# A change to a kernel

A Trainium2 kernel in raw Bass. Each change is traced through the code before it is run; then its result is given, and at the end why.

## The inputs

From the reference program:

~~~python
D_MODEL = 1024
BATCH = 1
SEQ = 512
DEPTH = 2
HEAD_DIM = 64
N_TOK_HEADS = 12
N_KV_HEADS = 3
GQA_GROUP = N_TOK_HEADS // N_KV_HEADS
N_MEM_HEADS = 4
N_MEM = 256
Q_W = N_TOK_HEADS * HEAD_DIM
KV_W = N_KV_HEADS * HEAD_DIM
QM_W = N_MEM_HEADS * HEAD_DIM
IN_W = Q_W + 2 * KV_W + QM_W
MIX_WIDTH = Q_W + QM_W
D_FF = -(-8 * D_MODEL // (3 * 256)) * 256
N_MIXERS = 3
BLOCK = 128
A_RADIUS = 128
C_GROUPS = ((128, 1), (512, 4), (2048, 16))
ROPE_THETA = 500000.0
ROPE_DIMS = HEAD_DIM // 4
AXIAL_THETA = 10000.0
GRID_W = 64
EPS = 1e-6
N_A = (DEPTH + 2) // N_MIXERS
N_B = (DEPTH + 1) // N_MIXERS
ATTN_SCALE = HEAD_DIM ** -0.5
DEPTH_2 = 1
RW_HEADS = 8
RW_HEAD_DIM = 64
RW_DIM = RW_HEADS * RW_HEAD_DIM
W_LORA = 64
A_LORA = 64
G_LORA = 128
GN_EPS = 64e-5
MLA_HEADS = 8
QK_NOPE = 64
QK_ROPE = 32
V_HEAD = 64
Q_LORA = 384
KV_LORA = 256
ROPE_THETA_2 = 10000.0
Q_BLOCK = 128
N_GROUPS = 4
EXPERTS_PER_GROUP = 8
N_EXPERTS = N_GROUPS * EXPERTS_PER_GROUP
TOP_K = 2
D_EXPERT = 256
def setup_inputs(seed=0):
    out = dict(first_inputs(seed))
    for name, value in second_inputs(seed + 1).items():
        if name != "x":
            out[name + "_2"] = value
    return out
def setup_inputs(seed=0):
    import zlib
    import numpy as np
    out = dict(_drawn_inputs(seed))
    spreads = {}
    factors = {'mem_norm_g': 2.865,
     'attn_sink': 8.0,
     'qk_norm_g': 7.762,
     'g_ffn_post': 2.87,
     'mix_norm_g_2': 5.446,
     'rw_w_up_2': 27.824,
     'rw_a0_2': 5.454,
     'rw_k_k_2': 24.824,
     'rw_k_a_2': 3.383,
     'rw_gn_w_2': 46.59,
     'rw_gn_b_2': 55.077,
     'mla_g_qa_2': 8.0,
     'mla_g_kva_2': 7.623,
     'ffn_norm_g_2': 14.521,
     'moe_b_group_2': 38.606,
     'moe_b_router_2': 44.701,
     'final_norm_g_2': 7.788}
    for name, (base, spread) in spreads.items():
        noise = np.random.default_rng([zlib.crc32(name.encode()), seed]).standard_normal(out[name].shape)
        drawn = base * np.exp(spread * noise) if base else spread * noise
        out[name] = __import__('jax').numpy.asarray(drawn.astype(out[name].dtype))
    for name, factor in factors.items():
        out[name] = (out[name] * factor).astype(out[name].dtype)
    return out
~~~

## The kernel

This version passes the check below. Parts that the changes do not touch are left out, as marked.

~~~python
from contextlib import ExitStack, nullcontext
import numpy as np
import concourse.bass as bass
from concourse import mybir
F32 = mybir.dt.float32
I32 = mybir.dt.int32
F32R = mybir.dt.float32r
U32 = mybir.dt.uint32
ALU = mybir.AluOpType
ACT = mybir.ActivationFunctionType
AX = mybir.AxisListType.X
P = 128
NT = 4
# ... lines 14 to 21 left out
CONST = {}
# ... lines 23 to 50 left out
    up = lambda n: (s // (2 * n) == t // (2 * n)) & (s % (2 * n) < n) & (t % (2 * n) >= n)
# ... lines 52 to 86 left out
    last = None
# ... lines 88 to 91 left out
    def up(self, *name):
        self.n += self.step
        self.at[name] = self.n
        self.by.last = (self.sem, self.n)
        return self.sem, self.step
# ... lines 97 to 99 left out
def build(nc, I, out, hn_scr, y_scr, x_scr, consts):
    with ExitStack() as ctx:
# ... lines 102 to 105 left out
        pe, vec, act, pool, queue = [Order() for _ in range(5)]
# ... lines 107 to 110 left out
        def place(name, col, n, dt=F32):
            assert 0 <= col and col + n <= AR_N, (name, col, n)
            if dt == F32:
                return arena[:, col:col + n]
            return nc.alloc_sbuf_tensor_at(name, [P, n], dt, offset=arena_at + 4 * col)[:, :]
# ... lines 116 to 121 left out
        X = i4(Xf)
# ... lines 123 to 126 left out
        C = place("C", top, NCONST)
        k_ = lambda n: C[:, CONST[n][0]:CONST[n][1]]
        ident = k_("ident")
# ... lines 130 to 137 left out
        st = place("st", st0, 900)
# ... lines 139 to 164 left out
        seat, freed = {}, [None] * 8
# ... lines 166 to 168 left out
        allb, mainb, sideb = Turn(range(8)), Turn(range(6)), Turn((6, 7))
        def bank(e, key, by, step, of=allb):
            b = of.ids[of.n % len(of.ids)]
            of.n += 1
            if freed[b] is not None:
                e.wait_ge(*freed[b][0][freed[b][1]])
            freed[b] = (by, step)
            seat[key if isinstance(key, tuple) else (key,)] = b
            return ps[b]
        held = lambda *key: ps[seat.get(key, 0) if Mark.counting else seat[key]]
        def mm(e, o, l, r, start, stop):
            return e.matmul(o, l, r, start=start, stop=stop, skip_group_check=True)
# ... lines 181 to 228 left out
        ZJ, MISCJ, CQJ, CKJ, QUJ, KVJ = (46, 47, 49, 50), 48, 51, 52, 53, 54
# ... lines 230 to 235 left out
        slot_done = {}
# ... lines 237 to 253 left out
        NORMS = dict(
# ... lines 255 to 258 left out
        NS = {tag: (small(4), small(4)) for tag in NORMS}
        p_norm, v_norm = mark("norm_turned", pe), mark("norm_step", vec)
        a_norm, g_pow = mark("norm_squared", act), mark("root_taken", pool)
        def a_norm_tile(e, tag, i):
            src, nt, D_, scr, g, dst = NORMS[tag]
# ... lines 264 to 268 left out
        def v_norm_tile(e, tag, i):
            src, nt, D_, scr, g, dst = NORMS[tag]
            ms, rs = [a[:, i:i + 1] for a in NS[tag]]
            e.wait_ge(*a_norm[tag, i])
            e.tensor_scalar(ms, ms, eps6, None, ALU.add).then_inc(*v_norm.up(tag, "ms", i))
# ... lines 274 to 281 left out
        def p_norm_tile(e, tag, i):
            src, nt, D_, scr, g, dst = NORMS[tag]
# ... lines 284 to 369 left out
        TM = place("TM", U0 + 9728, 1024)
# ... lines 371 to 429 left out
        def v_head_norm(e, i):
            H = QKV[:, i, 0:960].rearrange("p (h d) -> p h d", d=64)
            sq = PBf[:, 0:960].rearrange("p (h d) -> p h d", d=64)
            ms, rs = TM[:, 0:15], TM[:, 16:31]
# ... lines 434 to 456 left out
        def a_head_root(e, i):
            ms = TM[:, 0:15]
# ... lines 459 to 490 left out
        def p_scores(e, u):
            for h in range(4):
                by = (v_att, ("max", u["name"], h)) if u["mask"] is not None else (a_att, ("exp", u["name"], h))
                bk = bank(e, ("s", u["name"], h), *by)
                pairs = u["qk"](h)
# ... lines 496 to 637 left out
        def p_attention(e, l, names):
            us = [unit(*n) for n in names]
# ... lines 640 to 658 left out
        def v_attention(e, l, names, olds=None):
            us = [unit(*n) for n in names]
# ... lines 661 to 675 left out
        def a_attention(e, l, names):
            us = [unit(*n) for n in names]
# ... lines 678 to 720 left out
            e.tensor_tensor(HT[:, 4 * q:4 * q + 4, i * P:(i + 1) * P], k4(held(tag, "T", i, q)),
                            g[:, 4 * q:4 * q + 4].unsqueeze(2).broadcast_to((P, 4, P)), ALU.mult).then_inc(
                *v_post.up(*tag, "out", i, q))
# ... lines 724 to 807 left out
        def p_gate_up(e, l):
            hh = (k3(T16r), k3(HTr))
# ... lines 810 to 829 left out
                    e.scalar_tensor_tensor(TMPG[q], TMPG[q], 1.0, held("gu", l, c, q, 0), ALU.add, ALU.mult).then_inc(
                        *v_gu.up("t1", l, c, q))
                    e.wait_ge(*p_gu[l, c, q, 1])
                    e.wait_ge(*vec.last)
                    e.scalar_tensor_tensor(FT(2 * c + q), TMPG[q], 0.5, held("gu", l, c, q, 1), ALU.mult, ALU.mult).then_inc(
                        *v_gu.up("t2", l, c, q))
# ... lines 836 to 918 left out
        ZH, ZL = both("ZH", U0 + 7168, 4096), both("ZL", U0 + 11264, 4096)
        Z = k3(at("Z", 0, 7168))
# ... lines 921 to 923 left out
        def p_columns(e):
            first = p_rows(e, 0)
            hh = (k3(ZH[1]), k3(ZL[1]))
# ... lines 927 to 945 left out
        def v_columns(e):
# ... lines 947 to 961 left out
            for s4, (c0, nc_) in enumerate(ZC):
# ... lines 963 to 974 left out
                if s4 == 0:
                    e.wait_ge(*a_z["tanh", 13])
                    e.tensor_scalar(Z[:, 13, :], Z[:, 13, :], 0.5, 0.5, ALU.mult, ALU.add).then_inc(*v_z.up("g"))
            for _ in first:
                pass
        def a_columns(e):
            first = a_rows(e, 0)
            for q in range(4):
                c = slice(1024 * q, 1024 * q + 1024)
                e.wait_ge(*v_half["zh", q])
                e.activation(ZH[1][:, c], ZH[0][:, c], ACT.Copy).then_inc(*a_half.up("zh", q))
            seen = 0
            for s4, (c0, nc_) in enumerate(ZC):
                for q in range(nc_):
# ... lines 989 to 997 left out
                    e.activation(ZI[:, c % 2, 1:513], held("z", c), ACT.Copy).then_inc(*a_z.up("zi", c))
# ... lines 999 to 1001 left out
                if s4 == 0:
                    e.wait_ge(*v_z["z", 13])
                    e.activation(Z[0:64, 12, :], Z[0:64, 12, :], ACT.Tanh).then_inc(*a_z.up("tanh", 12))
                    e.activation(Z[:, 13, :], Z[:, 13, :], ACT.Tanh, scale=0.5).then_inc(*a_z.up("tanh", 13))
            for _ in first:
                pass
        zorder = [c0 + q for c0, nc_ in ZC for q in range(nc_)]
        before_c = {c: [d for d in zorder[:x] if d % 2 == c % 2][-1] for x, c in enumerate(zorder) if x >= 2}
        p_rw, v_rw, a_rw, g_rw = [mark(n, o) for n, o in (
            ("rw_bank", pe), ("rw_step", vec), ("rw_moved", act), ("rw_mask", pool))]
        v4 = lambda ap: ap.rearrange("p (m n) -> p m n", m=4)
        i8 = lambda ap: ap.rearrange("p (i n) -> p i n", i=8)
        by_half = lambda ap, cc: ap.rearrange("p (m c n) -> p m c n", c=2, n=64)[:, :, cc, :]
        SETS = []
        for q, base_ in enumerate((place("SET0", 0, 2560), at("SET1", 7168, 2560))):
            SETS.append((v4(base_[:, 0:1024]), base_[:, 1024:1536], base_[:, 1536:2048], base_[:, 2048:2560], small(8)))
        y_, yc, q_ = [place(n, 2560 + 512 * q, 512) for q, n in enumerate(("yv", "yc", "yq"))]
        o_ = [9728]
# ... lines 1020 to 1029 stand in the diff
        LEVELS = (2, 4, 8, 16, 32)
        misc = slot(MISCJ)
        wu, au, gu = misc[0:64, 0:512], misc[64:128, 0:512], misc[:, 512:1024]
# ... lines 1033 to 1038 stand in the diff
            loaded(e, MISCJ)
            e.wait_ge(*v_z["g"])
            bk = bank(e, ("w", j), a_rw, ("w", j), sideb)
            mm(e, bk, wu[:, cs], Z[0:64, 12, :], True, True).then_inc(*p_rw.up("w", j))
            bk = bank(e, ("a", j), a_rw, ("a", j), sideb)
            mm(e, bk, au[:, cs], Z[64:128, 12, :], True, True).then_inc(*p_rw.up("a", j))
# ... lines 1045 to 1049 left out
            bk = bank(e, ("kk", j), v_rw, ("kkmax", j), sideb)
            mm(e, bk, k_("bones"), D_[3], True, True).then_inc(*p_rw.up("kk", j))
            for _ in range(8):
                yield
            e.wait_ge(*v_rw["rk", j])
            bk = bank(e, ("bon", j), v_rw, ("ready", j), sideb)
            mm(e, bk, k_("bones"), T1, True, True).then_inc(*p_rw.up("bon", j))
            yield
        def a_rows(e, j):
            js, BON = slice(j, j + 1), SETS[j % 2][3]
# ... lines 1060 to 1062 left out
            e.activation(T0, held("w", j), ACT.Tanh, bias=w0h[:, js], scale=0.5).then_inc(*a_rw.up("w", j))
            e.wait_ge(*p_rw["a", j])
            e.activation(T4, held("a", j), ACT.Tanh, bias=a0h[:, js], scale=0.5).then_inc(*a_rw.up("a", j))
            yield
            yield
            e.wait_ge(*v_rw["scan", j])
            e.activation(T2, T1, ACT.Exp).then_inc(*a_rw.up("up", j))
            e.activation(T3, T1, ACT.Exp, scale=-1.0).then_inc(*a_rw.up("down", j))
            e.wait_ge(*v_rw["shift", j])
            e.activation(T0, T0, ACT.Exp).then_inc(*a_rw.up("e0", j))
# ... lines 1073 to 1076 left out
            e.activation(BON, BON, ACT.Sqrt).then_inc(*a_rw.up("kk", j))
            for _ in range(8):
                yield
        def v_rows(e, j):
            ARt, KH, BH, BON, Wc = SETS[j % 2]
            r_, k0_, v_ = Z[:, j, :], Z[:, 4 + j, :], Z[:, 8 + j, :]
            js = slice(j, j + 1)
            yield
            e.wait_ge(*a_rw["w", j])
            e.tensor_scalar(T0, T0, C1, C1, ALU.mult, ALU.add).then_inc(*v_rw.up("w", j))
            e.wait_ge(*vec.last)
            e.tensor_tensor_scan(T1, k_("keep"), T0, 0.0, ALU.mult, ALU.add).then_inc(*v_rw.up("scan", j))
# ... lines 1089 to 1092 left out
            e.wait_ge(*a_rw["a", j])
# ... lines 1094 to 1096 left out
            e.tensor_tensor(BON, T5, T5, ALU.mult).then_inc(*v_rw.up("kk2", j))
# ... lines 1098 to 1100 left out
            e.tensor_scalar(BON, held("kk", j), 1e-24, None, ALU.max).then_inc(*v_rw.up("kkmax", j))
            yield
            yield
            e.wait_ge(*a_rw["kk", j])
            e.reciprocal(BON, BON).then_inc(*v_rw.up("kkr", j))
            yield
            e.wait_ge(*vec.last)
            e.tensor_tensor(T5, T5, BON, ALU.mult).then_inc(*v_rw.up("kkn", j))
            e.wait_ge(*a_rw["e0", j])
            e.wait_ge(*vec.last)
            e.scalar_tensor_tensor(ARt[:, :, 0:128], v4(T0), -1.0, v4(T5), ALU.mult, ALU.mult).then_inc(*v_rw.up("at", j))
            yield
            e.tensor_tensor(ARt[:, :, 128:256], v4(T2), v4(r_), ALU.mult).then_inc(*v_rw.up("rt", j))
# ... lines 1114 to 1121 left out
            e.tensor_tensor(KH, T0, T3, ALU.mult).then_inc(*v_rw.up("kh", j))
            e.tensor_tensor(BH, T5, T3, ALU.mult).then_inc(*v_rw.up("bh", j))
            yield
            e.tensor_copy(Wc, T2.rearrange("p (c n) -> p c n", n=64)[:, :, 63]).then_inc(*v_rw.up("wc", j))
            e.scalar_tensor_tensor(T1, r_, gcol("rw_r_k_2")[:, js], T0, ALU.mult, ALU.mult).then_inc(*v_rw.up("rk", j))
# ... lines 1127 to 1134 stand in the diff
            yield
            e.wait_ge(*v_rw["sq", j])
            bk = bank(e, ("var", j), v_rw, ("var", j), sideb)
# ... lines 1138 to 1145 stand in the diff
            yield
            e.wait_ge(*v_rw["var", j])
            e.activation(q_, q_, ACT.Sqrt).then_inc(*a_rw.up("dev", j))
            for _ in range(4):
                yield
        def v_group_norm(e, j):
            BON, js = SETS[j % 2][3], slice(j, j + 1)
            yield
            e.wait_ge(*p_rw["mean", j])
            e.tensor_tensor(yc, y_, held("mean", j), ALU.subtract).then_inc(*v_rw.up("yc", j))
            e.wait_ge(*vec.last)
            e.tensor_tensor(q_, yc, yc, ALU.mult).then_inc(*v_rw.up("sq", j))
            yield
            e.wait_ge(*p_rw["var", j])
            e.tensor_scalar(q_, held("var", j), 64e-5, None, ALU.add).then_inc(*v_rw.up("var", j))
            yield
            yield
            e.wait_ge(*a_rw["dev", j])
            e.reciprocal(q_, q_).then_inc(*v_rw.up("rdev", j))
            yield
            e.wait_ge(*vec.last)
            e.tensor_tensor(yc, yc, q_, ALU.mult).then_inc(*v_rw.up("yn", j))
            e.wait_ge(*vec.last)
            e.tensor_scalar(yc, yc, gcol("rw_gn_w_2")[:, js], gcol("rw_gn_b_2")[:, js], ALU.mult, ALU.add).then_inc(
                *v_rw.up("yw", j))
            yield
            e.wait_ge(*vec.last)
            e.tensor_tensor(yc, yc, BON, ALU.add).then_inc(*v_rw.up("yb", j))
# ... lines 1174 to 1197 stand in the diff
                for m in range(4):
                    t = tr(e, bk[:, m * P:(m + 1) * P], src(m))
                t.then_inc(*p_rw.up("T", j, x))
            yield
            bk = bank(e, ("us", j), a_rw, ("us", j), mainb)
            e.wait_ge(*v_rw["gm", j, 7])
            e.wait_ge(*a_rw["T", j, 0])
            for it in range(8):
# ... lines 1206 to 1211 stand in the diff
                for q in range(2):
                    bk = bank(e, ("t1", j, lv, q), a_rw, ("t1", j, lv, q), mainb)
                    e.wait_ge(*(v_rw["x", j, lv - 1, 2 * q + 1] if lv else v_rw["x0", j, q]))
                    for r in range(4):
# ... lines 1216 to 1222 stand in the diff
                    for r in range(2):
                        it = 2 * q + r
                        if n < 32:
# ... lines 1226 to 1267 stand in the diff
                for hh in range(2):
                    hs = slice(64 * hh, 64 * hh + 64)
                    t = mm(e, bk[hs, 0:64], Fm[hs, c * 64:c * 64 + 64], Sst[hs, c * 64:c * 64 + 64], True, True)
                t.then_inc(*p_rw.up("st", j, c))
# ... lines 1272 to 1289 stand in the diff
                    e.wait_ge(*v_rw["gm", j, 7])
                if lv >= 2:
                    e.wait_ge(*p_rw["t1", j, lv - 2, 1])
                elif j:
# ... lines 1294 to 1389 stand in the diff
        QS = at("QS", 8832, 3072).rearrange("p (i h d) -> p i h d", i=4, h=8)
        QTh, KTh = [at(n, c, 2048).rearrange("p (h t) -> p h t", h=4) for n, c in (("QTh", 11904), ("KTh", 13952))]
        VV = at("VV", 22016, 2048).rearrange("p (i h d) -> p i h d", i=4, h=8)
        TMP = at("TMP", 26112, 512)
        GX = both("GX", 0, 4096)
        YR = Z[:, 0:4, :]
        posf = small(4)
# ... lines 1397 to 1403 stand in the diff
                for i in range(NT):
                    bk = bank(e, (name, i), even(i), (name, i))
# ... lines 1406 to 1411 stand in the diff
                    p_norm_tile(e, tag, i)
            loaded(e, QUJ)
            w = slot_w(768, 0, 3)(slot(QUJ))
            e.wait_ge(*v_norm["qd", "out", 3, 0])
            for i in range(NT):
                for h in range(2):
                    bk = bank(e, ("qu", i, h), even(h), ("qu", i, h))
                    for k in range(3):
                        t = mm(e, bk[:, 0:384], QDT[:, k, i * P:(i + 1) * P], w[:, k, 384 * h:384 * h + 384], k == 0, k == 2)
                    t.then_inc(*p_la.up("qu", i, h))
            slot_done[QUJ] = (p_la, ("qu", 3, 1))
            loaded(e, KVJ)
            w = slot_w(1024, 0, 2)(slot(KVJ))
            e.wait_ge(*v_norm["kd", "out", 3, 0])
            for i in range(NT):
                for h in range(2):
                    bk = bank(e, ("kv", i, h), a_la, ("v", i, h))
                    for k in range(2):
                        t = mm(e, bk, KDT[:, k, i * P:(i + 1) * P], w[:, k, 512 * h:512 * h + 512], k == 0, k == 1)
                    t.then_inc(*p_la.up("kv", i, h))
            slot_done[KVJ] = (p_la, ("kv", 3, 1))
            for g in range(2):
                for s, src in ((0, QS), (1, KF)):
                    for h in range(4):
                        bk = bank(e, ("hT", g, s, h), even(h), ("hT", g, s, h))
                        e.wait_ge(*v_la["kf"])
                        for i in range(4):
                            t = tr(e, bk[0:96, i * P:(i + 1) * P], src[:, i, 4 * g + h, :])
                        t.then_inc(*p_la.up("hT", g, s, h))
# ... lines 1441 to 1454 stand in the diff
                    if tag == "kd":
                        e.wait_ge(*p_norm["qd", i, 0])
                    a_norm_tile(e, tag, i)
            for i in range(NT):
                e.wait_ge(*p_la["qu", i, 0])
                e.activation(QS[:, i, 0:4, :], held("qu", i, 0)[:, 0:384].rearrange("p (h d) -> p h d", h=4),
                             ACT.Copy).then_inc(*a_la.up("qu", i, 0))
            for i in range(NT):
                for h in range(2):
                    e.wait_ge(*p_la["kv", i, h])
                    b4 = held("kv", i, h).rearrange("p (h d) -> p h d", h=4)
                    e.activation(KF[:, i, 4 * h:4 * h + 4, 0:64], b4[:, :, 0:64], ACT.Copy).then_inc(*a_la.up("k", i, h))
                    e.activation(VV[:, i, 4 * h:4 * h + 4, :], b4[:, :, 64:128], ACT.Copy).then_inc(*a_la.up("v", i, h))
            for q in range(4):
                a_split(e, GX, chunk(1024 * q), "gx", q)
            for g in range(2):
                for s, dst in ((0, QTh), (1, KTh)):
                    for h in (0, 2):
                        e.wait_ge(*p_la["hT", g, s, h])
# ... lines 1474 to 1480 stand in the diff
                return v_la.up(name)
            e.wait_ge(*d_small["all"])
            e.wait_ge(*a_rw["e0", 3])
# ... lines 1484 to 1486 left out
            e.tensor_tensor(a3(ang), posf.unsqueeze(2).broadcast_to((P, 4, 16)), k_("invf").unsqueeze(1).broadcast_to((P, 4, 16)),
# ... lines 1488 to 1506 left out
            e.tensor_tensor(nn, nn, ang, ALU.max).then_inc(*mk)
# ... lines 1508 to 1516 stand in the diff
            for i in range(NT):
                e.wait_ge(*p_la["qu", i, 1])
                e.tensor_copy(QS[:, i, 4:8, :], held("qu", i, 1)[:, 0:384].rearrange("p (h d) -> p h d", h=4)).then_inc(
                    *v_la.up("qu", i, 1))
            e.wait_ge(*p_la["ck", 3])
# ... lines 1522 to 1524 left out
            cb = lambda ap, h: a3(ap).unsqueeze(2).broadcast_to((P, 4, h, 16))
            qv = lambda ap: ap.rearrange("p (i h c) -> p i h c", i=4, h=8)
            e.wait_ge(*a_la["v", 3, 1])
            v_rotate(e, v_la, QS[:, :, :, 64:80], QS[:, :, :, 80:96], QS[:, :, :, 64:80], QS[:, :, :, 80:96],
                     cb(cosm, 8), cb(sinm, 8), qv(HL[1][:, 0:512]), qv(HL[0][:, 0:512]), "rope", "q")
            v_rotate(e, v_la, CK[:, :, 256:272], CK[:, :, 272:288], CK[:, :, 256:272], CK[:, :, 272:288],
                     a3(cosm), a3(sinm), a3(TMP[:, 320:384]), a3(TMP[:, 384:448]), "rope", "k")
            e.wait_ge(*vec.last)
            e.tensor_copy(KF[:, :, :, 64:96], CK[:, :, 256:288].unsqueeze(2).broadcast_to((P, 4, 8, 32))).then_inc(*v_la.up("kf"))
            for g in range(2):
                for s, dst in ((0, QTh), (1, KTh)):
                    for h in (1, 3):
                        e.wait_ge(*p_la["hT", g, s, h])
                        e.tensor_copy(dst[0:96, h, :], held("hT", g, s, h)[0:96, :]).then_inc(*v_la.up("hT", g, s, h))
# ... lines 1539 to 1545 left out
        def p_branches(e):
            hh = (k3(GX[1]), k3(HTr))
            e.wait_ge(*v_rw["yr", 3])
# ... lines 1549 to 1611 left out
        def v_hn_turn(e, i):
            fng = gcol("ffn_norm_g_2")
            for q in range(2):
                e.wait_ge(*p_ou["hn", i, q])
                e.tensor_tensor(HT[:, 4 * q:4 * q + 4, i * P:(i + 1) * P], k4(held("hn", i, q)),
                                fng[:, 4 * q:4 * q + 4].unsqueeze(2).broadcast_to((P, 4, P)), ALU.mult).then_inc(
# ... lines 1618 to 1638 left out
        def v_out_stage(e):
# ... lines 1640 to 1642 left out
            for h in range(2):
                if h == 0:
                    v_take(e, OUTJ(1), 4096)
                for i in range(NT):
                    xs = X[:, i, 512 * h:512 * h + 512]
                    e.wait_ge(*p_ou["ou", h, i])
                    e.tensor_tensor(xs, xs, held("ou", h, i), ALU.add).then_inc(*v_ou.up("x", h, i))
# ... lines 1650 to 1762 left out
        def v_router(e):
# ... lines 1764 to 1771 left out
            two = lambda ap: ap.unsqueeze(1).broadcast_to((P, 2, 4, 32))
# ... lines 1773 to 1959 left out
        def a_expert_down(e, n):
            e.wait_ge(*p_mo["aT", n])
            e.activation(AT_[n % 2], held("aT", n)[:, 0:256].rearrange("p (k t) -> p k t", k=2), ACT.Copy).then_inc(
# ... lines 1963 to 1966 left out
            e.activation(YB[n % 2][:, 0:512], held("y", n, 0), ACT.Copy).then_inc(*a_mo.up("y", n, 0))
# ... lines 1968 to 2001 left out
                    e.sem_inc(m.sem, m.at.get(("last",), 0) - m.at["first",])
# ... lines 2003 to 2088 left out
        def tensor(e):
# ... lines 2090 to 2094 left out
            for l in range(2):
# ... lines 2096 to 2103 left out
                p_attention(e, l, order_of(l))
                p_wo(e, l)
# ... lines 2106 to 2114 stand in the diff
            experts(e, (p_mo,), x=p_expert_x, up=p_expert_up, down=p_expert_down)
        def vector(e):
# ... lines 2117 to 2120 left out
            for l in range(2):
# ... lines 2122 to 2138 left out
                v_attention(e, l, order_of(l))
                v_wo(e, l)
# ... lines 2141 to 2148 stand in the diff
            experts(e, (v_mo,), x=v_expert_x, up=v_expert_up, down=v_expert_down)
            v_final(e)
        def scalar(e):
# ... lines 2152 to 2154 left out
            for l in range(2):
# ... lines 2156 to 2171 left out
                a_attention(e, l, order_of(l))
                a_wo(e, l)
# ... lines 2174 to 2181 stand in the diff
            experts(e, (a_mo, *d_y), up=a_expert_up, down=a_expert_down)
            a_final(e)
        def gpsimd(e):
            e.memset(nhalf, -0.5).then_inc(*g_pow.up("half"))
            e.wait_ge(*g_pow["half"])
            def norm(tag):
                for i in range(NORMS[tag][1]):
                    g_root(e, NS[tag][0][:, i:i + 1], NS[tag][1][:, i:i + 1], v_norm[tag, "ms", i], tag, i)
# ... lines 2190 to 2251 left out
~~~

## The check

Each version is built for the chip and then run in the instruction-level simulator with its race detector on. The run must end, and the outputs must be finite and agree with the reference within bounds. A version can fail by a data race, a semaphore race, a deadlock, NaN or inf, wrong values, a read of memory that it has not written, or a refusal by the build. The simulator fills memory that was never written with NaN and refuses most reads of bytes that still belong to an earlier tile.

## Change 1, to the kernel above

~~~diff
--- before.py
+++ after.py
@@ -1020,10 +1020,12 @@
         def buf(name, n):
             o_[0] += n
             return at(name, o_[0] - n, n)
-        Vt, Kt, Bt, At = [v4(buf(n, 512)) for n in ("Vt", "Kt", "Bt", "At")]
-        GM, XX = i8(buf("GM", 4096)), i8(buf("XX", 2048))
+        Vt0, Kt, Bt = [v4(buf(n, 512)) for n in ("Vt", "Kt", "Bt")]
+        VT = [Vt0, v4(place("Vt1", 9216, 512))]
+        GMS = [i8(buf("GM0", 4096)), i8(place("GM1", 16384, 4096))]
+        XX, AU = i8(buf("XX", 2048)), i8(buf("AU", 1024))
         LM = [i8(buf(f"LM{x}", 1024)) for x in range(2)]
-        T1b, PP, Us, Q2 = i8(buf("T1b", 1024)), i8(buf("PP", 1024)), i8(buf("Us", 512)), v4(buf("Q2", 512))
+        T1b, PP, Q2 = i8(buf("T1b", 1024)), i8(buf("PP", 1024)), v4(buf("Q2", 512))
         Fm, Ec, Sst = buf("Fm", 512), buf("Ec", 512), buf("Sst", 512)
         T0, T1, T2, T3, T4, T5 = [buf(f"T{x}", 512) for x in range(6)]
         C1 = -0.5 * float(np.exp(-0.5))
@@ -1033,6 +1035,7 @@
         def item(it):
             hh, m = it // 4, it % 4
             return m, hh, slice(64 * hh, 64 * hh + 64)
+        pairs = [(m, m + 4) for m in range(4)]
         def p_rows(e, j):
             D_ = SETS[j % 2]
             cs = slice(j * P, (j + 1) * P)
@@ -1127,8 +1130,10 @@
             yield
             e.wait_ge(*p_rw["bon", j])
             e.tensor_tensor(BON, held("bon", j), v_, ALU.mult).then_inc(*v_rw.up("ready", j))
+        def p_gate(e, j, of):
+            bk = bank(e, ("gate", j), v_rw, ("yr", j), of)
+            mm(e, bk, gu[:, j * P:(j + 1) * P], Z[:, 13, :], True, True).then_inc(*p_rw.up("gate", j))
         def p_group_norm(e, j):
-            cs = slice(j * P, (j + 1) * P)
             e.wait_ge(*v_rw["y", j])
             bk = bank(e, ("mean", j), v_rw, ("yc", j), sideb)
             mm(e, bk, k_("bmean"), y_, True, True).then_inc(*p_rw.up("mean", j))
@@ -1138,8 +1143,8 @@
             mm(e, bk, k_("bmean"), q_, True, True).then_inc(*p_rw.up("var", j))
             for _ in range(4):
                 yield
-            bk = bank(e, ("gate", j), v_rw, ("yr", j), sideb)
-            mm(e, bk, gu[:, cs], Z[:, 13, :], True, True).then_inc(*p_rw.up("gate", j))
+            if j < 3:
+                p_gate(e, j, sideb)
             yield
         def a_group_norm(e, j):
             yield
@@ -1174,24 +1179,24 @@
             e.wait_ge(*p_rw["gate", j])
             e.wait_ge(*vec.last)
             e.tensor_tensor(Z[:, j, :], yc, held("gate", j), ALU.mult).then_inc(*v_rw.up("yr", j))
-        def p_chunks(e, j):
+        def p_front(e, j):
             ARt, KH, BH, BON, Wc = SETS[j % 2]
-            v_ = Z[:, 8 + j, :]
+            GM, Vt, v_ = GMS[j % 2], VT[j % 2], Z[:, 8 + j, :]
             e.wait_ge(*v_rw["ready", j])
-            for it in range(8):
-                m, hh, hs = item(it)
-                ms = slice(m * P, (m + 1) * P)
-                bk = bank(e, ("gm", j, it), v_rw, ("gm", j, it), mainb)
-                mm(e, bk[:, 0:256], BH[hs, ms], ARt[hs, m, :], True, True)
-                mm(e, bk[:, 256:512], KH[hs, ms], ARt[hs, m, :], True, True).then_inc(*p_rw.up("gm", j, it))
-                if it % 2:
-                    yield
-            for q in range(2):
-                bk = bank(e, ("low", j, q), v_rw, ("low", j, q), mainb)
-                for r in range(4):
-                    m, hh, hs = item(4 * q + r)
-                    t = mm(e, bk[:, r * P:(r + 1) * P], ARt[hs, m, 0:128], BH[hs, m * P:(m + 1) * P], True, True)
-                t.then_inc(*p_rw.up("low", j, q))
+            for two in pairs:
+                bks = [bank(e, ("gm", j, it), v_rw, ("gm", j, it), mainb) for it in two]
+                for x, L in ((0, BH), (256, KH)):
+                    for it, bk in zip(two, bks):
+                        m, hh, hs = item(it)
+                        t = mm(e, bk[:, x:x + 256], L[hs, m * P:(m + 1) * P], ARt[hs, m, :], True, True)
+                t.then_inc(*p_rw.up("gm", j, two[0]))
+                yield
+            bks = [bank(e, ("low", j, q), v_rw, ("low", j, q), mainb) for q in range(2)]
+            for two in pairs:
+                for q, it in enumerate(two):
+                    m, hh, hs = item(it)
+                    t = mm(e, bks[q][:, m * P:(m + 1) * P], ARt[hs, m, 0:128], BH[hs, m * P:(m + 1) * P], True, True)
+            t.then_inc(*p_rw.up("low", j))
             for x, src in enumerate((lambda m: v_[:, m * P:(m + 1) * P], lambda m: KH[:, m * P:(m + 1) * P],
                                      lambda m: BH[:, m * P:(m + 1) * P], lambda m: ARt[:, m, 0:128])):
                 bk = bank(e, ("T", j, x), a_rw, ("T", j, x), mainb)
@@ -1206,6 +1211,47 @@
                 m, hh, hs = item(it)
                 t = mm(e, bk[:, it * 64:it * 64 + 64], GM[:, it, 256:384], Vt[:, m, hs], True, True)
             t.then_inc(*p_rw.up("us", j))
+            yield
+        def a_front(e, j):
+            for _ in range(4):
+                yield
+            halves_of = lambda ap: ap.rearrange("p (m h n) -> p m h n", m=4, h=2)
+            for x, dst in enumerate((VT[j % 2], Kt, Bt)):
+                e.wait_ge(*p_rw["T", j, x])
+                e.activation(dst, v4(held("T", j, x)), ACT.Copy).then_inc(*a_rw.up("T", j, x))
+            e.wait_ge(*p_rw["T", j, 3])
+            e.activation(AU.rearrange("p (h m) n -> p m h n", h=2)[:, :, :, 0:64], halves_of(held("T", j, 3)), ACT.Copy).then_inc(
+                *a_rw.up("T", j, 3))
+            yield
+            e.wait_ge(*p_rw["us", j])
+            e.activation(AU[:, :, 64:128], i8(held("us", j)), ACT.Copy).then_inc(*a_rw.up("us", j))
+            yield
+        def v_front(e, j):
+            GM = GMS[j % 2]
+            if j > 1:
+                e.wait_ge(*p_rw["y", j - 2])
+            for two in pairs:
+                e.wait_ge(*p_rw["gm", j, two[0]])
+                for it in two:
+                    e.tensor_tensor(GM[:, it, :], held("gm", j, it), k_("mgram"), ALU.mult).then_inc(*v_rw.up("gm", j, it))
+                yield
+            bc = lambda n: k_(n).unsqueeze(1).broadcast_to((P, 4, P))
+            e.wait_ge(*p_rw["low", j])
+            if j:
+                e.wait_ge(*p_rw["pp", j - 1, 1])
+            for q in range(2):
+                xs, xt = XX[:, 4 * q:4 * q + 4, 0:128], XX[:, 4 * q:4 * q + 4, 128:256]
+                e.tensor_tensor(xs, v4(held("low", j, q)), bc("low1"), ALU.mult).then_inc(*v_rw.up("low", j, q))
+                if q == 0:
+                    e.wait_ge(*v_rw["gm", j, 7])
+                e.tensor_tensor(xt, GM[:, 4 * q:4 * q + 4, 0:128], bc("up1"), ALU.mult).then_inc(*v_rw.up("up", j, q))
+                e.wait_ge(*vec.last)
+                e.tensor_tensor(xs, xs, bc("ident"), ALU.add).then_inc(*v_rw.up("xs", j, q))
+                e.tensor_tensor(xt, xt, bc("ident"), ALU.add).then_inc(*v_rw.up("x0", j, q))
+            yield
+            yield
+        def p_middle(e, j):
+            GM, Vt = GMS[j % 2], VT[j % 2]
             for lv, n in enumerate(LEVELS):
                 x = lv % 2
                 e.wait_ge(*g_rw["lm", j, lv])
@@ -1216,7 +1262,7 @@
                         it = 4 * q + r
                         t = mm(e, bk[:, r * P:(r + 1) * P], LM[x][:, it, :], XX[:, it, 0:128], True, True)
                     t.then_inc(*p_rw.up("t1", j, lv, q))
-                yield
+                    yield
                 for q in range(4):
                     bk = bank(e, ("x", j, lv, q), v_rw, ("x", j, lv, q), mainb)
                     e.wait_ge(*a_rw["t1", j, lv, q // 2])
@@ -1226,42 +1272,95 @@
                             mm(e, bk[:, r * 256:r * 256 + 128], XX[:, it, 128:256], T1b[:, it, :], True, True)
                         t = mm(e, bk[:, r * 256 + 128:r * 256 + 256], T1b[:, it, :], XX[:, it, 128:256], True, True)
                     t.then_inc(*p_rw.up("x", j, lv, q))
-                    if q == 1:
+                    if q % 2:
                         yield
-            e.wait_ge(*a_rw["T", j, 3])
+            e.wait_ge(*a_rw["us", j])
             for q in range(2):
                 bk = bank(e, ("pp", j, q), a_rw, ("pp", j, q), mainb)
                 e.wait_ge(*v_rw["x", j, 4, 2 * q + 1])
-                if q == 0:
-                    e.wait_ge(*a_rw["us", j])
                 for r in range(4):
                     it = 4 * q + r
+                    t = mm(e, bk[:, r * P:r * P + 128], XX[:, it, 128:256], AU[:, it, :], True, True)
+                t.then_inc(*p_rw.up("pp", j, q))
+            yield
+            rows_of = (slice(0, 64), slice(64, 128))
+            fb = [bank(e, ("f", j, cc), v_rw, ("f", j, cc), mainb) for cc in range(2)]
+            e.wait_ge(*a_rw["pp", j, 1])
+            for two in pairs:
+                for cc, cr in enumerate(rows_of):
+                    for it in two:
+                        m, hh, hs = item(it)
+                        t = mm(e, fb[cc][hs, m * 64:m * 64 + 64], PP[cr, it, 0:64], Bt[cr, m, hs], True, True)
+            t.then_inc(*p_rw.up("f", j))
+            yield
+            eb_ = [bank(e, ("e", j, cc), v_rw, ("e", j, cc), mainb) for cc in range(2)]
+            for two in pairs:
+                for cc, cr in enumerate(rows_of):
+                    for it in two:
+                        m, hh, hs = item(it)
+                        mm(e, eb_[cc][hs, m * 64:m * 64 + 64], Bt[cr, m, hs], PP[cr, it, 64:128], True, False)
+                for cc, cr in enumerate(rows_of):
+                    for it in two:
+                        m, hh, hs = item(it)
+                        t = mm(e, eb_[cc][hs, m * 64:m * 64 + 64], Kt[cr, m, hs], Vt[cr, m, hs], False, True)
+            t.then_inc(*p_rw.up("e", j))
+            bk = bank(e, ("q2", j), v_rw, ("q2", j), mainb)
+            for two in pairs:
+                for it in two:
                     m, hh, hs = item(it)
-                    mm(e, bk[:, r * P:r * P + 64], XX[:, it, 128:256], At[:, m, hs], True, True)
-                    t = mm(e, bk[:, r * P + 64:r * P + 128], XX[:, it, 128:256], Us[:, it, :], True, True)
-                t.then_inc(*p_rw.up("pp", j, q))
-            yield
+                    t = mm(e, bk[hs, m * P:(m + 1) * P], PP[:, it, 0:64], GM[:, it, 128:256], True, True)
+            t.then_inc(*p_rw.up("q2", j))
+            yield
+        def a_middle(e, j):
+            for lv in range(5):
+                for q in range(2):
+                    e.wait_ge(*p_rw["t1", j, lv, q])
+                    e.activation(T1b[:, 4 * q:4 * q + 4, :], v4(held("t1", j, lv, q)), ACT.Copy).then_inc(
+                        *a_rw.up("t1", j, lv, q))
+                    yield
+                yield
+                yield
+            for q in range(2):
+                e.wait_ge(*p_rw["pp", j, q])
+                e.activation(PP[:, 4 * q:4 * q + 4, :], v4(held("pp", j, q)), ACT.Copy).then_inc(*a_rw.up("pp", j, q))
+            yield
+            yield
+            yield
+        def v_middle(e, j):
+            ARt, KH, BH, BON, Wc = SETS[j % 2]
+            for lv, n in enumerate(LEVELS):
+                yield
+                yield
+                for q in range(4):
+                    a0_ = 0 if n < 32 else 128
+                    xs = XX[:, 2 * q:2 * q + 2, a0_:256]
+                    e.wait_ge(*p_rw["x", j, lv, q])
+                    if q == 0:
+                        e.wait_ge(*vec.last)
+                    e.tensor_tensor(xs, xs, held("x", j, lv, q).rearrange("p (i n) -> p i n", i=2)[:, :, a0_:256],
+                                    ALU.add).then_inc(*v_rw.up("x", j, lv, q))
+                    if q % 2:
+                        yield
+            yield
+            e.wait_ge(*p_rw["f", j])
             for cc in range(2):
-                cr = slice(64 * cc, 64 * cc + 64)
-                bk = bank(e, ("f", j, cc), v_rw, ("f", j, cc), mainb)
-                for it in range(8):
-                    m, hh, hs = item(it)
-                    if cc == 0 and it % 4 == 0:
-                        e.wait_ge(*a_rw["pp", j, it // 4])
-                    t = mm(e, bk[hs, m * 64:m * 64 + 64], PP[cr, it, 0:64], Bt[cr, m, hs], True, True)
-                t.then_inc(*p_rw.up("f", j, cc))
-                bk = bank(e, ("e", j, cc), v_rw, ("e", j, cc), mainb)
-                for it in range(8):
-                    m, hh, hs = item(it)
-                    mm(e, bk[hs, m * 64:m * 64 + 64], Bt[cr, m, hs], PP[cr, it, 64:128], True, False)
-                    t = mm(e, bk[hs, m * 64:m * 64 + 64], Kt[cr, m, hs], Vt[cr, m, hs], False, True)
-                t.then_inc(*p_rw.up("e", j, cc))
-                yield
-            bk = bank(e, ("q2", j), v_rw, ("q2", j), mainb)
-            for it in range(8):
-                m, hh, hs = item(it)
-                t = mm(e, bk[hs, m * P:(m + 1) * P], PP[:, it, 0:64], GM[:, it, 128:256], True, True)
-            t.then_inc(*p_rw.up("q2", j))
+                e.tensor_tensor(by_half(Fm, cc), held("f", j, cc)[:, 0:256].rearrange("p (m n) -> p m n", m=4),
+                                k_("ident64").unsqueeze(1).broadcast_to((P, 4, 64)), ALU.add).then_inc(*v_rw.up("f", j, cc))
+            yield
+            e.wait_ge(*p_rw["e", j])
+            for cc in range(2):
+                e.tensor_tensor(by_half(Ec, cc), held("e", j, cc)[:, 0:256].rearrange("p (m n) -> p m n", m=4),
+                                Wc.rearrange("p (m c) -> p m c", c=2)[:, :, cc:cc + 1].broadcast_to((P, 4, 64)),
+                                ALU.mult).then_inc(*v_rw.up("e", j, cc))
+            e.wait_ge(*vec.last)
+            e.tensor_copy(Sst[:, 64:128], Ec[:, 0:64]).then_inc(*v_rw.up("st", j, 0))
+            e.wait_ge(*p_rw["q2", j])
+            e.tensor_tensor(Q2, v4(held("q2", j)), ARt[:, :, 128:256], ALU.add).then_inc(*v_rw.up("q2", j))
+            yield
+        def p_scan(e, j):
+            GM, Vt = GMS[j % 2], VT[j % 2]
+            if j == 3:
+                p_gate(e, j, mainb)
             for c in range(1, 7):
                 bk = bank(e, ("st", j, c), v_rw, ("st", j, c), mainb)
                 e.wait_ge(*v_rw["st", j, c - 1])
@@ -1272,18 +1371,39 @@
                 yield
             bk = bank(e, ("y", j), v_rw, ("y", j), mainb)
             e.wait_ge(*v_rw["st", j, 6])
-            for it in range(8):
-                m, hh, hs = item(it)
+            for two in pairs:
+                m = two[0]
                 ms = slice(m * P, (m + 1) * P)
-                mm(e, bk[hs, ms], PP[:, it, 64:128], GM[:, it, 128:256], True, False)
-                t = mm(e, bk[hs, ms], Vt[:, m, hs], GM[:, it, 384:512], False, True)
+                for it in two:
+                    mm(e, bk[item(it)[2], ms], PP[:, it, 64:128], GM[:, it, 128:256], True, False)
+                for it in two:
+                    hs = item(it)[2]
+                    t = mm(e, bk[hs, ms], Vt[:, m, hs], GM[:, it, 384:512], False, True)
                 for cc in range(2):
                     c = 2 * m + cc
-                    if c:
-                        t = mm(e, bk[hs, c * 64:c * 64 + 64], Sst[hs, c * 64:c * 64 + 64], Q2[hs, m, cc * 64:cc * 64 + 64],
-                               False, True)
+                    for it in two:
+                        hs = item(it)[2]
+                        if c:
+                            t = mm(e, bk[hs, c * 64:c * 64 + 64], Sst[hs, c * 64:c * 64 + 64], Q2[hs, m, cc * 64:cc * 64 + 64],
+                                   False, True)
             t.then_inc(*p_rw.up("y", j))
+            yield
+        def a_scan(e, j):
+            for _ in range(7):
+                yield
+        def v_scan(e, j):
+            Wc = SETS[j % 2][4]
+            for c in range(1, 7):
+                e.wait_ge(*p_rw["st", j, c])
+                e.wait_ge(*vec.last)
+                e.scalar_tensor_tensor(Sst[:, c * 64 + 64:c * 64 + 128], held("st", j, c)[:, 0:64], Wc[:, c:c + 1],
+                                       Ec[:, c * 64:c * 64 + 64], ALU.mult, ALU.add).then_inc(*v_rw.up("st", j, c))
+                yield
+            e.wait_ge(*p_rw["y", j])
+            e.tensor_copy(y_, held("y", j)).then_inc(*v_rw.up("y", j))
+            yield
         def g_masks(e, j):
+            GM = GMS[j % 2]
             for lv, n in enumerate(LEVELS):
                 x = lv % 2
                 if lv == 0:
@@ -1294,96 +1414,22 @@
                     e.wait_ge(*p_rw["t1", j - 1, 4 if lv == 0 else 3, 1])
                 e.tensor_tensor(LM[x], GM[:, :, 0:128], k_(f"up{n}").unsqueeze(1).broadcast_to((P, 8, P)),
                                 ALU.mult).then_inc(*g_rw.up("lm", j, lv))
-        def a_chunks(e, j):
-            for _ in range(4):
-                yield
-            for x, dst in enumerate((Vt, Kt, Bt, At)):
-                e.wait_ge(*p_rw["T", j, x])
-                e.activation(dst, v4(held("T", j, x)), ACT.Copy).then_inc(*a_rw.up("T", j, x))
-            yield
-            e.wait_ge(*p_rw["us", j])
-            e.activation(Us, i8(held("us", j)), ACT.Copy).then_inc(*a_rw.up("us", j))
-            for lv in range(5):
-                for q in range(2):
-                    e.wait_ge(*p_rw["t1", j, lv, q])
-                    e.activation(T1b[:, 4 * q:4 * q + 4, :], v4(held("t1", j, lv, q)), ACT.Copy).then_inc(
-                        *a_rw.up("t1", j, lv, q))
-                yield
-                yield
-            for q in range(2):
-                e.wait_ge(*p_rw["pp", j, q])
-                e.activation(PP[:, 4 * q:4 * q + 4, :], v4(held("pp", j, q)), ACT.Copy).then_inc(*a_rw.up("pp", j, q))
-            for _ in range(9):
-                yield
-        def v_chunks(e, j):
-            ARt, KH, BH, BON, Wc = SETS[j % 2]
-            if j:
-                e.wait_ge(*p_rw["y", j - 1])
-            for it in range(8):
-                e.wait_ge(*p_rw["gm", j, it])
-                e.tensor_tensor(GM[:, it, :], held("gm", j, it), k_("mgram"), ALU.mult).then_inc(*v_rw.up("gm", j, it))
-                if it % 2:
-                    yield
-            bc = lambda n: k_(n).unsqueeze(1).broadcast_to((P, 4, P))
-            for q in range(2):
-                xs, xt = XX[:, 4 * q:4 * q + 4, 0:128], XX[:, 4 * q:4 * q + 4, 128:256]
-                e.wait_ge(*p_rw["low", j, q])
-                e.tensor_tensor(xs, v4(held("low", j, q)), bc("low1"), ALU.mult).then_inc(*v_rw.up("low", j, q))
-                if q == 0:
-                    e.wait_ge(*v_rw["gm", j, 7])
-                e.tensor_tensor(xt, GM[:, 4 * q:4 * q + 4, 0:128], bc("up1"), ALU.mult).then_inc(*v_rw.up("up", j, q))
-                e.wait_ge(*vec.last)
-                e.tensor_tensor(xs, xs, bc("ident"), ALU.add).then_inc(*v_rw.up("xs", j, q))
-                e.tensor_tensor(xt, xt, bc("ident"), ALU.add).then_inc(*v_rw.up("x0", j, q))
-            yield
-            for lv, n in enumerate(LEVELS):
-                yield
-                for q in range(4):
-                    a0_ = 0 if n < 32 else 128
-                    xs = XX[:, 2 * q:2 * q + 2, a0_:256]
-                    e.wait_ge(*p_rw["x", j, lv, q])
-                    if q == 0:
-                        e.wait_ge(*vec.last)
-                    e.tensor_tensor(xs, xs, held("x", j, lv, q).rearrange("p (i n) -> p i n", i=2)[:, :, a0_:256],
-                                    ALU.add).then_inc(*v_rw.up("x", j, lv, q))
-                    if q == 1:
-                        yield
-            yield
-            for cc in range(2):
-                e.wait_ge(*p_rw["f", j, cc])
-                e.tensor_tensor(by_half(Fm, cc), held("f", j, cc)[:, 0:256].rearrange("p (m n) -> p m n", m=4),
-                                k_("ident64").unsqueeze(1).broadcast_to((P, 4, 64)), ALU.add).then_inc(*v_rw.up("f", j, cc))
-                e.wait_ge(*p_rw["e", j, cc])
-                e.tensor_tensor(by_half(Ec, cc), held("e", j, cc)[:, 0:256].rearrange("p (m n) -> p m n", m=4),
-                                Wc.rearrange("p (m c) -> p m c", c=2)[:, :, cc:cc + 1].broadcast_to((P, 4, 64)),
-                                ALU.mult).then_inc(*v_rw.up("e", j, cc))
-                yield
-            e.wait_ge(*p_rw["q2", j])
-            e.tensor_tensor(Q2, v4(held("q2", j)), ARt[:, :, 128:256], ALU.add).then_inc(*v_rw.up("q2", j))
-            e.wait_ge(*vec.last)
-            e.tensor_copy(Sst[:, 64:128], Ec[:, 0:64]).then_inc(*v_rw.up("st", j, 0))
-            for c in range(1, 7):
-                e.wait_ge(*p_rw["st", j, c])
-                e.wait_ge(*vec.last)
-                e.scalar_tensor_tensor(Sst[:, c * 64 + 64:c * 64 + 128], held("st", j, c)[:, 0:64], Wc[:, c:c + 1],
-                                       Ec[:, c * 64:c * 64 + 64], ALU.mult, ALU.add).then_inc(*v_rw.up("st", j, c))
-                yield
-            e.wait_ge(*p_rw["y", j])
-            e.tensor_copy(y_, held("y", j)).then_inc(*v_rw.up("y", j))
-        def recurrence(e, chunks, group_norm, rows):
+        def together(main, other):
+            for _ in main:
+                next(other, None)
+            for _ in other:
+                pass
+        def recurrence(e, front, middle, scan, group_norm, rows):
+            for _ in front(e, 0):
+                pass
             for j in range(4):
                 def side(j=j):
                     if j:
                         yield from group_norm(e, j - 1)
                     if j < 3:
                         yield from rows(e, j + 1)
-                other = side()
-                for _ in chunks(e, j):
-                    next(other, None)
-                for _ in other:
-                    pass
-            for _ in group_norm(e, 3):
-                pass
+                together(middle(e, j), side())
+                together(scan(e, j), front(e, j + 1) if j < 3 else iter(()))
         p_la, v_la, a_la = mark("la_bank", pe), mark("la_step", vec), mark("la_moved", act)
         KF = at("KF", 3200, 3072).rearrange("p (i h d) -> p i h d", i=4, h=8)
         YMT = k3(at("YMT", 6272, 2048))
@@ -1397,7 +1443,7 @@
         ang, nn, cosm, sinm = [TMP[:, 64 * q:64 * q + 64] for q in range(4)]
         a3 = lambda ap: ap.rearrange("p (i c) -> p i c", i=4)
         even = lambda n: a_la if n % 2 == 0 else v_la
-        def p_latent(e):
+        def p_latent(e, other):
             for name, j_, n, x in (("cq", CQJ, 384, 0), ("ck", CKJ, 288, 0)):
                 loaded(e, j_)
                 w = slot_w(n)(slot(j_))
@@ -1406,6 +1452,7 @@
                     for k in range(8):
                         t = mm(e, bk[:, 0:n], HT[:, k, i * P:(i + 1) * P], w[:, k, :], k == 0, k == 7)
                     t.then_inc(*p_la.up(name, i))
+                    next(other, None)
                 slot_done[j_] = (p_la, (name, 3))
             for tag in ("qd", "kd"):
                 for i in range(NT):
@@ -1441,14 +1488,16 @@
                 e.wait_ge(*a_la["hT", g, 1, 2])
                 e.wait_ge(*v_la["hT", g, 1, 3])
                 p_attention(e, 2, order_of(2, g))
-        def a_latent(e):
+        def a_latent(e, other):
             e.wait_ge(*v_la["ang"])
             e.activation(sinm, ang, ACT.Sin).then_inc(*a_la.up("sin"))
             e.activation(cosm, nn, ACT.Sin).then_inc(*a_la.up("cos"))
             for name, dst, n in (("cq", CQ, 384), ("ck", CK, 288)):
-                for i in (0, 2):
-                    e.wait_ge(*p_la[name, i])
-                    e.activation(dst[:, i, :], held(name, i)[:, 0:n], ACT.Copy).then_inc(*a_la.up(name, i))
+                for i in range(NT):
+                    if i % 2 == 0:
+                        e.wait_ge(*p_la[name, i])
+                        e.activation(dst[:, i, :], held(name, i)[:, 0:n], ACT.Copy).then_inc(*a_la.up(name, i))
+                    next(other, None)
             for tag in ("qd", "kd"):
                 for i in range(NT):
                     e.wait_ge(*even(i)["ck" if tag == "kd" else "cq", i])
@@ -1474,7 +1523,7 @@
                         e.activation(dst[0:96, h, :], held("hT", g, s, h)[0:96, :], ACT.Copy).then_inc(
                             *a_la.up("hT", g, s, h))
                 a_attention(e, 2, order_of(2, g))
-        def v_latent(e):
+        def v_latent(e, other):
             ni = TMP[:, 256:320].bitcast(I32)
             def step(name="step"):
                 e.wait_ge(*vec.last)
@@ -1508,9 +1557,11 @@
             mk = step("ang")
             e.tensor_scalar(nn, nn, -1.0, float(np.pi / 2), ALU.mult, ALU.add).then_inc(*mk)
             for name, dst, n in (("cq", CQ, 384), ("ck", CK, 288)):
-                for i in (1, 3):
-                    e.wait_ge(*p_la[name, i])
-                    e.tensor_copy(dst[:, i, :], held(name, i)[:, 0:n]).then_inc(*v_la.up(name, i))
+                for i in range(NT):
+                    if i % 2:
+                        e.wait_ge(*p_la[name, i])
+                        e.tensor_copy(dst[:, i, :], held(name, i)[:, 0:n]).then_inc(*v_la.up(name, i))
+                    next(other, None)
             for tag in ("qd", "kd"):
                 for i in range(NT):
                     v_norm_tile(e, tag, i)
@@ -2106,9 +2157,9 @@
                 p_gate_up(e, l)
                 p_down(e, l)
             p_columns(e)
-            recurrence(e, p_chunks, p_group_norm, p_rows)
-            slot_done[MISCJ] = (p_rw, ("gate", 3))
-            p_latent(e)
+            recurrence(e, p_front, p_middle, p_scan, p_group_norm, p_rows)
+            slot_done[MISCJ] = slot_done[MISCJ + 2] = (p_rw, ("y", 3))
+            p_latent(e, p_group_norm(e, 3))
             p_branches(e)
             p_out(e)
             p_router(e)
@@ -2141,8 +2192,8 @@
                 v_gate_up(e, l)
                 v_down(e, l)
             v_columns(e)
-            recurrence(e, v_chunks, v_group_norm, v_rows)
-            v_latent(e)
+            recurrence(e, v_front, v_middle, v_scan, v_group_norm, v_rows)
+            v_latent(e, v_group_norm(e, 3))
             v_branches(e)
             v_out_stage(e)
             v_router(e)
@@ -2174,8 +2225,8 @@
                 a_gate_up(e, l)
                 a_down(e, l)
             a_columns(e)
-            recurrence(e, a_chunks, a_group_norm, a_rows)
-            a_latent(e)
+            recurrence(e, a_front, a_middle, a_scan, a_group_norm, a_rows)
+            a_latent(e, a_group_norm(e, 3))
             a_branches(e)
             a_out_stage(e)
             a_router(e)
~~~

### Trace

1. The diff, hunk by hunk.
   - Buffers: `At` and `Us` go. `AU` (8x128), `VT` (two copies) and `GMS` (two copies, `GM1` at column 16384, `Vt1` at 9216) come.
   - `pairs` is added. `p_gate` takes the gate matmul out of `p_group_norm` for j = 3.
   - `p_chunks` becomes `p_front`, `p_middle` and `p_scan`. The semaphore steps "gm", "low", "f" and "e" are merged.
   - ACT and Vector functions are split the same way. `g_masks` picks `GMS[j % 2]`.
   - `recurrence` runs `middle` beside `side`, then `scan` beside the next `front`.
   - The latent functions take `other`, which is group norm 3. `slot_done[MISCJ]` and `slot_done[MISCJ + 2]` become `("y", 3)`.

2. Buffer sums. Before: 9728 + 2048 + 4096 + 2048 + 2048 + 2048 + 512 + 512 = 23040 ahead of `Fm`. After: 9728 + 1536 + 4096 + 2048 + 1024 + 2048 + 2048 + 512 = 23040. The later buffers keep their columns. The absolute places of `GM1` and `Vt1` depend on slot lines left out. The new `slot_done` for MISCJ and MISCJ + 2 fits them sharing those slots.

3. Do merged gm matmuls put two row tiles in one bank? `bks` gives each item of a pair its own bank, and each bank gets only its own `hs` rows. In "low", `bks[q]` takes only hh = q. In "f", `fb[cc]` takes only rows `cr`, with outputs on separate `hs` partitions. No bank × quadrant gets two row tiles here.

4. Do start flags wipe open sums? The Trainium skill's PSUM page states that a first matmul clears the bits of the whole bank on the quadrants it writes. In "e", for each m, starts go to (bank cc, half hs), four different regions, and the `Kt` additions finish before the next m starts. In "y", for each m, the two starts hit different halves, and all additions to those columns come before the next m. The sums are kept.

5. Write-after-read on shared buffers. `Kt`, `Bt` and `AU` are rewritten in `a_front(j+1)` after `p_rw["T", j+1, x]`, which PE issues after the "pp", "f" and "e" of j; matmuls complete in program order. `XX` is rewritten after `e.wait_ge(*p_rw["pp", j - 1, 1])`. `GMS[j % 2]` is rewritten after `p_rw["y", j - 2]`. The masks' reads of it lead through "lm" and "t1" to that "y". These are ordered.

6. `AU` contents. `AU.rearrange("p (h m) n -> p m h n", h=2)[:, :, :, 0:64]` receives the transposed A, item = 4·hh + m, matching `item`. Columns 64:128 take "us". `p_middle` waits `a_rw["us", j]` before "pp", later on ACT than all T copies. One 128-wide matmul replaces two of 64. Shapes agree.

7. Middle yields. PE per level: t1 q0, t1 q1, x q1, x q3, four segments. ACT: four. Vector: two empty, then two. The tail is three each ("pp", "f", "e"/"q2"). The 23 segments line up.

8. Bank turns in scan for j < 3, main bank numbers relative to st5 = b: low takes b+1 and b+2, T takes b+3, b+4, b+5 and b, st6 takes b+1, us b+2, y b+3. T3 waits on Vector's "st" 5, which Vector does before its low wait. st6 waits on `v_rw["low", j + 1, 0]`, done in Vector's fifth front segment, before its st6 wait. No cycle arises there.

9. Bank turns in scan for j = 3. The code is `if j == 3: p_gate(e, j, mainb)`, and `p_gate` calls `bank(e, ("gate", j), v_rw, ("yr", j), of)`. `bank` takes `of.ids[of.n % len(of.ids)]`, with `mainb = Turn(range(6))`, and records `freed[b] = (v_rw, ("yr", 3))`. Let the gate take bank g. Then `for c in range(1, 7)` takes a bank each time: c = 1 gives g+1, c = 2 g+2, c = 3 g+3, c = 4 g+4, c = 5 g+5, and c = 6 gives g+6, which modulo 6 is g again. `together(scan(e, j), front(e, j + 1) if j < 3 else iter(()))` adds no banks between for j = 3.

10. What does c = 6 wait for? `if freed[b] is not None: e.wait_ge(*freed[b][0][freed[b][1]])` makes PE wait on `v_rw` step ("yr", 3). Is that step reachable without PE going on? It is `e.tensor_tensor(Z[:, j, :], yc, held("gate", j), ALU.mult).then_inc(*v_rw.up("yr", j))`, the end of `v_group_norm(e, 3)`, now run only inside `v_latent`. Before that, in Vector's program order, `v_scan(e, 3)` waits `p_rw["st", 3, 6]` and `p_rw["y", 3]`. PE issues both only after the blocked wait. Could the Vector semaphore reach the value otherwise? `up` adds a step per call, so ("yr", 3) has a higher value than everything ahead of it and is not met by earlier Vector steps. In the version before, the gate used `sideb` and was issued after `y`, so no such return existed.

11. Does anything let PE skip it? `held` and `bank` have no exception for this key, and the turn's starting value does not matter, since seven consecutive takes from six banks always return to the first. The Turn class body is left out, but the index expression and the increment `of.n += 1` are printed.

12. Remaining places. In `p_latent`, "cq" 1 could fall on the bank of "mean" 3, whose release `yc` comes after Vector's wait on cq 1; the `allb` count is not printed, so that stays open. `v_group_norm` needs seven nexts and gets eight, so `yr` would come before the norms. `SETS[1][3]` under `QS` is read before the "qu" copies, which follow `v_norm["qd", "out", 3, 0]`. That order holds.

13. Weighing: the memory moves and accumulation groups hold up. The gate bank in the last scan is taken again by st 6 while its release lies behind st 6 and y. The cycle is the same on every schedule and comes before the latent part. The forecast is that PE and Vector will wait on each other for ever in `p_scan(e, 3)`.

Verdict before the run: it deadlocks (chance of passing: 3 in 100).

### Result

The version deadlocked.

~~~text
DeadlockException: Deadlock detected!
simulate(): machine quiescent with 30 timeline(s) still parked — deadlock:
  core 0 I-13972: parked on SemWait { wait: SyncWait { sync_type: semaphore, id: 136, ant_name: Some("rw_bank"), wait_mode: sem_ge_imm, wait_value: Some(233), wait_reg: None }, receive_overhead_ns: 11 }
  core 0 I-16502: parked on SemWait { wait: SyncWait { sync_type: semaphore, id: 141, ant_name: Some("la_step"), wait_mode: sem_ge_imm, wait_value: Some(12), wait_reg: None }, receive_overhead_ns: 8 }
[cut]
~~~

## Trying a fix

Step 10 found it. By the printed steps `rw_bank` 233 is ("st", 3, 6), awaited by Vector; `la_step` 12 is likely ACT's wait for "ang". The gate's bank needs an earlier release: copied into dead `Z[:, 3, :]`. Step 12's cq 1 hazard is mended too.

~~~diff
--- before.py
+++ after.py
@@ -1132,5 +1132,5 @@
             e.tensor_tensor(BON, held("bon", j), v_, ALU.mult).then_inc(*v_rw.up("ready", j))
         def p_gate(e, j, of):
-            bk = bank(e, ("gate", j), v_rw, ("yr", j), of)
+            bk = bank(e, ("gate", j), v_rw, ("yr" if j < 3 else "gate", j), of)
             mm(e, bk, gu[:, j * P:(j + 1) * P], Z[:, 13, :], True, True).then_inc(*p_rw.up("gate", j))
         def p_group_norm(e, j):
@@ -1179,5 +1179,6 @@
             e.wait_ge(*p_rw["gate", j])
             e.wait_ge(*vec.last)
-            e.tensor_tensor(Z[:, j, :], yc, held("gate", j), ALU.mult).then_inc(*v_rw.up("yr", j))
+            gate = held("gate", j) if j < 3 else Z[:, j, :]
+            e.tensor_tensor(Z[:, j, :], yc, gate, ALU.mult).then_inc(*v_rw.up("yr", j))
         def p_front(e, j):
             ARt, KH, BH, BON, Wc = SETS[j % 2]
@@ -1394,4 +1395,8 @@
         def v_scan(e, j):
             Wc = SETS[j % 2][4]
+            if j == 3:
+                e.wait_ge(*p_rw["gate", j])
+                e.wait_ge(*vec.last)
+                e.tensor_copy(Z[:, j, :], held("gate", j)).then_inc(*v_rw.up("gate", j))
             for c in range(1, 7):
                 e.wait_ge(*p_rw["st", j, c])
@@ -1559,8 +1564,8 @@
             for name, dst, n in (("cq", CQ, 384), ("ck", CK, 288)):
                 for i in range(NT):
+                    next(other, None)
                     if i % 2:
                         e.wait_ge(*p_la[name, i])
                         e.tensor_copy(dst[:, i, :], held(name, i)[:, 0:n]).then_inc(*v_la.up(name, i))
-                    next(other, None)
             for tag in ("qd", "kd"):
                 for i in range(NT):
~~~

Vector copies the gate before it waits for st 1, so st 6 finds its bank released. `Z[:, 3, :]` was last read in `v_rows` and is the output of "yr" anyway, so no new space is needed. With `next(other, None)` first, "yc" no longer waits for cq 1. The remaining risk is a race or overlap in left-out placements of `GM1`, `Vt1` or the latent buffers that the deadlock hid; a pass is more likely than not. Chance of passing: 73 in 100.

The patched version passed the check.

The pass confirms that releasing the gate's bank by the copy ends the cycle; the patched version was not run on a chip. The patch cures the fault and keeps the early gate in `mainb`, at the price of one more Vector copy. Moving `next(other, None)` was not run alone. It puts the odd-tile latent copies behind the norm steps, and whether cq 1 really met "mean" rests on the unprinted `allb` count.

## Why change 1 failed

A rotating bank can be taken again only if its recorded release is reachable without the take that waits for it. Before the change the gate used `sideb` and was issued after "y", with Vector's norm running on directly after the recurrence, so "yr" waited for no later take. The cycle is in the semaphore waits of the code itself, so a chip would hang too (not run).

The trace in hindsight. The forecast was right. Steps 9 and 10 decided it, and both hold. Recounted, the middle has 4·5 + 3 = 23 segments, the buffers come to 23040 both ways, and `v_group_norm` needs seven of the eight nexts. Step 2's slot places and the `allb` count in step 12 rested on left-out lines. The deadlocked run does not settle step 12's doubt, since it stopped earlier. In the patched version the doubt no longer matters: Vector computes "yc" before it waits for cq 1, and the gate's bank is released before the latent part begins, wherever `allb` stands.

To carry over. When a consumer is moved to a later phase while its producer's bank is taken early from a rotating set, count the takes until that bank comes round, and check that its release does not lie behind a wait on the step that retakes it, or on anything that the same engine issues after that step.
